# A change to a kernel

A Trainium2 kernel in raw Bass for eight cores. Each change is traced through the code before it is run; then its result is given, and at the end why.

## The inputs

From the reference program:

~~~python
D_MODEL = 1024
BATCH = 8
SEQ = 2048
DEPTH = 1
DEC_BATCH = 128
DEC_SEQ = 8
PAST_LEN = 16384
PAGE_SIZE = 128
MIX_DIM = D_MODEL
CONV_DIM = MIX_DIM // 2
CONV_HEADS = 8
CONV_W = 3
POOL_DIM = MIX_DIM - CONV_DIM
POOL_WINDOWS = (2, 4, 8, 16)
POOL_GROUPS = len(POOL_WINDOWS)
POOL_GDIM = POOL_DIM // POOL_GROUPS
POOL_HIST = max(POOL_WINDOWS) - 1
IN_DIM = 3 * CONV_DIM + POOL_DIM
D_FF = 2816
EPS = 1e-6
kernel_name = "hybrid_conv_pool_macaron_decode_step"
def setup_inputs(seed: int = 0) -> dict:
    key = jax.random.key(seed)
    ks = jax.random.split(key, 24)
    f = jnp.float32
    nrm = lambda k, shape, s: jax.random.normal(k, shape, f) * s
    return {
        "x_prompt": nrm(ks[0], (BATCH, SEQ, D_MODEL), 1.0),
        "x_sample": nrm(ks[1], (DEC_BATCH, DEC_SEQ, D_MODEL), 1.0),
        "state_conv": nrm(ks[2], (DEC_BATCH, CONV_W - 1, CONV_DIM), 0.5),
        "state_pool": nrm(ks[3], (DEC_BATCH, POOL_HIST, POOL_DIM), 1.0),
        "norm_ffn1": 1.0 + nrm(ks[4], (D_MODEL,), 0.05),
        "ffn1_gate": nrm(ks[5], (D_MODEL, D_FF), D_MODEL ** -0.5),
        "ffn1_up": nrm(ks[6], (D_MODEL, D_FF), D_MODEL ** -0.5),
        "ffn1_down": nrm(ks[7], (D_FF, D_MODEL), D_FF ** -0.5),
        "norm_mix": 1.0 + nrm(ks[8], (D_MODEL,), 0.05),
        "w_in": nrm(ks[9], (D_MODEL, IN_DIM), D_MODEL ** -0.5),
        "conv_w": nrm(ks[10], (CONV_W, CONV_DIM), CONV_W ** -0.5),
        "pool_w": nrm(ks[11], (POOL_GROUPS, POOL_GDIM, POOL_GDIM), POOL_GDIM ** -0.5),
        "pool_scale": 1.0 + nrm(ks[12], (POOL_DIM,), 0.05),
        "w_out": nrm(ks[13], (MIX_DIM, D_MODEL), MIX_DIM ** -0.5),
        "norm_ffn2": 1.0 + nrm(ks[14], (D_MODEL,), 0.05),
        "ffn2_gate": nrm(ks[15], (D_MODEL, D_FF), D_MODEL ** -0.5),
        "ffn2_up": nrm(ks[16], (D_MODEL, D_FF), D_MODEL ** -0.5),
        "ffn2_down": nrm(ks[17], (D_FF, D_MODEL), D_FF ** -0.5),
        "norm_final": 1.0 + nrm(ks[18], (D_MODEL,), 0.05),
    }
~~~

## The kernel

This version passes the check below. Parts that the changes do not touch are left out, as marked.

~~~python
import numpy as np
import concourse.bass as bass
import concourse.mybir as mybir
from concourse.bass_utils import run_bass_kernel_spmd
F32 = mybir.dt.float32
BF16 = mybir.dt.bfloat16
ALU = mybir.AluOpType
AF = mybir.ActivationFunctionType
NCORES = 8
D = 1024
DFF = 2816
KC = 8
TP = 2048
TS = 128
NT = 17
NTOK = TP + TS
SSEQ = 16
ST = 8
CONVD = 512
POOLD = 512
EPS = 1e-6
WINDOWS = (2, 4, 8, 16)
BLOCKS = {1: [[0, 1, 2, 3], [4, 5, 6, 7], [8, 9, 10, 11], [12, 13, 14, 15], [16, 17, 18], [19, 20, 21]],
          2: [[0, 1], [2, 3, 4, 5], [6, 7, 8, 9], [10, 11, 12, 13], [14, 15, 16, 17], [18, 19, 20, 21]]}
NRING = 6
NHP = 4
NFILL = 60
FILL_GAP = 250
ISSUE_GAP = 60
RATE = 285
FIRST_CUTS = [[((0, 1), (1, 2), (2, 3), (3, 4)), ((0, 2), (2, 3), (3, 4)), ((0, 2), (2, 4)), ((0, 2), (2, 4))],
              [((0, 1), (1, 2), (2, 4)), ((0, 2), (2, 4)), ((0, 2), (2, 4)), ((0, 2), (2, 4))]]
PE_TILES = 8
SAME_ENG_SYNC = True
MM = {512: 216, 256: 109, 128: 56}
# ... lines 36 to 38 left out
class Prog:
    ENGS = ("pe", "act", "dve", "pool", "sp")
    LAT = {"pe": 260, "act": 140, "dve": 150, "pool": 200, "sp": 100}
    def __init__(self):
        self.order = []
        self.byeng = {e: [] for e in self.ENGS}
        self.res = {}
    def op(self, eng, fn, reads=(), writes=(), dma=False, after=(), c=100, nbytes=0, chain=False, lazy=False, stop=False, idle=0):
        o = Op()
        o.lazy, o.stop = lazy, stop
        o.idle = FILL_GAP if lazy else idle
        o.chain = chain
        o.eng, o.fn, o.dma, o.sig = eng, fn, dma, False
        o.sem = None
        o.val = 0
        o.cost = c
        o.nbytes = nbytes
        o.extra_waits = []
        deps = set()
        for r in reads:
            st = self.res.get(r)
            if st is not None and st[0] is not None:
                deps.add(st[0])
        for w in writes:
            st = self.res.get(w)
            if st is not None:
                if st[0] is not None:
                    deps.add(st[0])
                deps.update(st[1])
        for r in reads:
            st = self.res.setdefault(r, [None, []])
            st[1].append(o)
        for w in writes:
            self.res[w] = [o, []]
        deps.update(after)
        deps.discard(o)
        o.deps = deps
        o.gidx = len(self.order)
        self.order.append(o)
        self.byeng[eng].append(o)
        return o
    def alias(self, new_ids, old_ids):
        acc = []
        for r in old_ids:
            st = self.res.get(r)
            if st is None:
                continue
            if st[0] is not None:
                acc.append(st[0])
            acc.extend(st[1])
        for n in new_ids:
            st = self.res.setdefault(n, [None, []])
            st[1].extend(acc)
    def schedule(self):
# ... lines 93 to 116 left out
        def release(o, us, w):
            for u in us:
                left[u] -= 1
                at[u] = max(at.get(u, 0.0), w + (self.LAT[u.eng] if (u.eng != o.eng or o.dma) else 30))
                if not left[u]:
                    ready[u.eng].append(u)
        while todo:
# ... lines 124 to 130 left out
            if o.stop:
                idle = [z for z in ready["pe"] if z.lazy]
                todo -= len(idle)
                for z in idle:
                    ready["pe"].remove(z)
                    self.order.remove(z)
            release(o, issued[o], free[e] - 30)
# ... lines 138 to 145 left out
    def finalize(self, nc, sems, dma_sems):
# ... lines 147 to 149 left out
        for o in self.order:
            best = {}
            dmadeps = []
            for d in o.deps:
                if d.dma:
                    dmadeps.append(d)
                    continue
                if (not o.dma) and d.eng == o.eng and (o.eng == "pe" or not SAME_ENG_SYNC):
                    continue
                cur = best.get(d.eng)
# ... lines 160 to 184 left out
    def emit_engine(self, e, eng):
        waited = {}
        for o in self.byeng[e]:
            ws = [(d.sem, d.val) for d in o.waits] + o.extra_waits
            for (s, v) in ws:
                if waited.get(s, 0) < v:
                    eng.wait_ge(s, v)
                    waited[s] = v
            ins = o.fn(eng)
            if o.sig and ins is not None:
                ins.then_inc(o.sem, 16 if o.dma else 1)
def act_c(n):
    return 165 + int(0.85 * n)
def dve_c(n):
    return 155 + int(1.045 * n)
def build_nc():
    nc = bass.Bass("TRN2", target_bir_lowering=False)
    P = Prog()
    def din(name, shape):
        return nc.dram_tensor(name, list(shape), F32, kind="ExternalInput").ap()
    def dout(name, shape):
        return nc.dram_tensor(name, list(shape), F32, kind="ExternalOutput").ap()
# ... lines 207 to 209 left out
    spl_d = din("spl", [128, 4 * SSEQ * 23])
    norm_ffn1 = din("norm_ffn1", [D])
    ffn1_gate = din("ffn1_gate", [22, 128, 1024])
    ffn1_up = din("ffn1_up", [22, 128, 1024])
# ... lines 214 to 216 left out
    chan = din("chan", [128, 16])
    pool_w = din("pool_w", [128, 512])
    w_out = din("w_out", [8, 128, 1024])
    norm_ffn2 = din("norm_ffn2", [D])
    ffn2_gate = din("ffn2_gate", [22, 128, 1024])
    ffn2_up = din("ffn2_up", [22, 128, 1024])
    ffn2_down = din("ffn2_down", [22, 128, 1024])
    norm_final = din("norm_final", [D])
    yp = dout("yp", [TP, D])
    ys = dout("ys", [TS, D])
    ncp = dout("ncp", [128, 8])
    npp = dout("npp", [128, 64])
    ncs = dout("ncs", [128, 4 * SSEQ * 10])
    nps = dout("nps", [128, 4 * SSEQ * 23])
    xres = nc.alloc_sbuf_tensor("xres", [128, NT, D], F32)
    hT = nc.alloc_sbuf_tensor("hT", [128, KC, NTOK], BF16)
    ring = nc.alloc_sbuf_tensor("ring", [128, NRING, 4096], BF16)
    SCR = nc.alloc_sbuf_tensor("scr", [128, 4096], F32)
    hp = nc.alloc_sbuf_tensor("hp", [128, NHP, D], BF16)
    junk = nc.alloc_sbuf_tensor("junk", [128, D], BF16)
    gbc = nc.alloc_sbuf_tensor("gbc", [128, 2, D], F32)
    wsum = nc.alloc_sbuf_tensor("wsum", [128, 4, 256], F32)
    idb = nc.alloc_sbuf_tensor("idb", [128, 128], BF16)
    stt = nc.alloc_sbuf_tensor("stt", [128, 32], F32)
    ones = SCR[0:1, 3424:3552]
    grow = wsum[0:1, :, :].rearrange("p a b -> p (a b)")
    nhalf = nc.alloc_sbuf_tensor("nhalf", [128, 1], F32)
    idf = SCR[:, 3552:3680]
    deps_t = nc.alloc_sbuf_tensor("deps_t", [128, 1], F32)
    cw = nc.alloc_sbuf_tensor("cw", [128, 16], F32)
    rc = nc.alloc_sbuf_tensor("rc", [128, 16], F32)
    poolw = nc.alloc_sbuf_tensor("poolw", [128, 4, 128], F32)
    poolb = SCR[:, 3296:3552].bitcast(BF16).rearrange("p (g t) -> p g t", g=4)
    pext = nc.alloc_sbuf_tensor("pext", [128, 4, 16 + 256], F32)
    vexts = nc.alloc_sbuf_tensor("vexts", [128, 4, SSEQ * 10], F32)
    pexts = nc.alloc_sbuf_tensor("pexts", [128, 4, SSEQ * 23], F32)
    aT = SCR[:, 0:2048].bitcast(BF16).rearrange("p (b j t) -> p b j t", b=2, j=4)
    sg = SCR[:, 2048:3072].rearrange("p (k t) -> p k t", k=2)
    mixT = SCR[:, 0:2048].bitcast(BF16).rearrange("p (b c t) -> p b c t", b=2, c=8)
    Csb = SCR[:, 2048:2304]
    tbuf = SCR[:, 2304:2560]
    Sa = SCR[:, 2560:2928]
    Sb = SCR[:, 2928:3296]
    Bsb = SCR[:, 3808:4064]
    iot = SCR[:, 3296:3424]
    vext = nc.alloc_sbuf_tensor("vext", [128, 2, 258], F32)
    vhalo = nc.alloc_sbuf_tensor("vhalo", [128, 4, 2], F32)
    Bsb2 = nc.alloc_sbuf_tensor("Bsb2", [128, 256], F32)
    tbuf2 = nc.alloc_sbuf_tensor("tbuf2", [128, 256], F32)
    FFN_SCR_IDS = [("aT", b, j, q) for b in range(2) for j in range(4) for q in range(4)] + [("sg", 0), ("sg", 1)]
    MIX_SCR_IDS = [("mixT", b, c) for b in range(2) for c in range(8)] + [("Csb",), ("Bsb",), ("tbuf",), ("Sa",), ("Sb",)]
    ps = [nc.alloc_psum_tensor("ps%d" % b, [128, 512], F32) for b in range(8)]
    def ring_gu(s):
        return ring[:, s, :].rearrange("p (j k f) -> p j k f", j=4, k=8)
    def ring_dn(s):
        return ring[:, s, :].rearrange("p (j d) -> p j d", j=4)
    P.op("pool", lambda e: e.iota(iot[:, :], [[1, 128]], base=0, channel_multiplier=-1,
                                  allow_small_or_imprecise_dtypes=True), writes=[("iot",)], c=250)
    P.op("dve", lambda e: e.tensor_single_scalar(out=idf[:, :], in_=iot[:, :], scalar=0.0, op=ALU.is_equal),
         reads=[("iot",)], writes=[("idf",)], c=230)
    ident = P.op("dve", lambda e: e.tensor_copy(out=idb[:, :], in_=idf[:, :]), reads=[("idf",)], writes=[("idb",)], c=230)
    P.op("pool", lambda e: e.memset(nhalf[:, :], -0.5), writes=[("nhalf",)], c=90)
    P.op("pool", lambda e: e.memset(deps_t[:, :], EPS), writes=[("deps_t",)], c=90)
    P.op("pool", lambda e: e.iota(rc[:, :], [[1, 16]], base=1, channel_multiplier=0,
                                  allow_small_or_imprecise_dtypes=True), writes=[("rc",)], c=150)
    P.op("dve", lambda e: e.reciprocal(out=rc[:, :], in_=rc[:, :]), reads=[("rc",)], writes=[("rc",)], c=240)
    P.op("act", lambda e: e.activation(out=stt[:, 31:32], in_=nhalf[:, :], func=AF.Silu),
         reads=[("nhalf",)], writes=[("warm",)], c=1500)
    def warm_up(e):
        ins = None
        for _ in range(4):
            ins = e.matmul(ps[5][:, 0:128], lhsT=idb[:, :], rhs=idb[:, :], start=True, stop=True)
        return ins
    ffn_w = {1: (ffn1_gate, ffn1_up, ffn1_down), 2: (ffn2_gate, ffn2_up, ffn2_down)}
    ffn_slots = {}
    mix_slots = {}
    def load_unit(W, c0, nb, slot, off=0, after=()):
        src = W[c0:c0 + nb].rearrange("j p f -> p j f")
        dst = ring[:, slot, off * 1024:(off + nb) * 1024].rearrange("p (j f) -> p j f", j=nb)
        return P.op("pool", lambda e: e.dma_start(out=dst, in_=src), dma=True,
                    writes=[("ring", slot, off + jj) for jj in range(nb)],
                    after=after, c=600 if nb == 1 else 900, nbytes=nb * 128 * 4096, chain=True,
                    idle=ISSUE_GAP if nb == 1 else 0)
    def load_ffn_part(f, b, pch, slot, off=0, after=()):
        blk = BLOCKS[f][b]
        op = load_unit(ffn_w[f]["gud".index(pch)], blk[0], len(blk), slot, off, after)
        ffn_slots[(f, b, pch)] = (slot, off)
        return op
    def load_ffn_block(f, b, slots, after=()):
        return [load_ffn_part(f, b, pch, slot, 0, after) for pch, slot in zip("gud", slots)][-1]
    def load_mix_units(names, after=()):
        for i, nm in enumerate(("C", "u", "B", "p", "o1", "o0")):
            if nm in names:
                mix_slots[nm] = i
                if nm in ("C", "u", "B", "p"):
                    load_unit(w_in, {"B": 0, "C": 1, "u": 2, "p": 3}[nm] * 4, 4, i, 0, after)
                else:
                    load_unit(w_out, int(nm[1]) * 4, 4, i, 0, after)
    first_ops = {}
    def load_first(pch, jj, after=()):
        i = "gud".index(pch)
        ffn_slots[(1, 0, pch)] = (i, 0)
        first_ops[(pch, jj)] = load_unit(ffn_w[1][i], jj, 1, i, jj, after)
    xload = {}
    def load_x(tt, after=(), eng="sp"):
        src = xp[tt * 128:(tt + 1) * 128, :] if tt < 16 else xs[:, :]
        xload[tt] = P.op(eng, lambda e: e.dma_start(out=xres[:, tt, :], in_=src),
                         writes=[("x", tt, 0), ("x", tt, 1)], dma=True, after=after, c=420 if eng == "sp" else 600, nbytes=128 * 4096, chain=True,
                         idle=0 if eng == "sp" else ISSUE_GAP)
    def load_gbc(i, g_ap):
        P.op("sp", lambda e: e.dma_start(out=gbc[:, i, :], in_=g_ap.partition_broadcast(128)),
             writes=[("gbc", i)], dma=True, c=420, nbytes=128 * 4096, chain=True)
# ... lines 329 to 331 left out
    def stat(k, j):
        return stt[:, k * 4 + j:k * 4 + j + 1]
    def nA1(tt, after=()):
        k = hp_cnt[0] % NHP
        hp_cnt[0] += 1
        hp_of[tt] = k
        P.op("act", lambda e: e.activation(out=junk[:, :], in_=xres[:, tt, :], func=AF.Square,
                                           scale=float(D) ** -0.5, accum_out=stat(k, 0)),
             reads=[("x", tt, 0), ("x", tt, 1)], writes=[("st", k), ("junk",)], c=1250, after=after)
    def nA2(tt):
        k = hp_of[tt]
        P.op("pool", lambda e: e.tensor_tensor(out=stat(k, 1), in0=stat(k, 0), in1=deps_t[:, :], op=ALU.add),
             reads=[("st", k), ("deps_t",)], writes=[("st", k)], c=290)
        P.op("pool", lambda e: e.tensor_tensor(out=stat(k, 2), in0=stat(k, 1), in1=nhalf[:, :], op=ALU.pow),
             reads=[("st", k), ("nhalf",)], writes=[("st", k)], c=600)
    def nA3(tt, gi):
        k = hp_of[tt]
        P.op("dve", lambda e: e.scalar_tensor_tensor(out=hp[:, k, :], in0=xres[:, tt, :], scalar=stat(k, 2),
                                                     in1=gbc[:, gi, :], op0=ALU.mult, op1=ALU.mult),
             reads=[("x", tt, 0), ("x", tt, 1), ("st", k), ("gbc", gi)], writes=[("hp", k)], c=1290)
    last_t = [None]
    def norm_B(tt):
        k = hp_of[tt]
        def transpose_dma(e):
            return e.dma_start_transpose(out=hT[:, :, tt * 128:(tt + 1) * 128], in_=hp[:, k, :])
        last_t[0] = P.op("sp", transpose_dma, reads=[("hp", k)], writes=[("hT", tt)], dma=True, c=1240, nbytes=262144)
    tb_cnt = [0]
    def norm_B_pe(tt):
        k = hp_of[tt]
        bank = (7, 6)[tb_cnt[0] % 2]
        tb_cnt[0] += 1
        pst = ps[bank][:, :].bitcast(BF16)
        def pe_fn(e):
            ins = None
            for kc in range(KC):
                ins = e.transpose(out=pst[:, kc * 128:(kc + 1) * 128], in_=hp[:, k, kc * 128:(kc + 1) * 128],
                                  identity=idb[:, :])
            return ins
        P.op("pe", pe_fn, reads=[("hp", k), ("idb",)], writes=[("ps", bank)], c=700)
        src = pst.rearrange("p (a b) -> p a b", a=KC)
        dst = hT[:, :, tt * 128:(tt + 1) * 128]
        if tb_cnt[0] % 2 == 1 or tt >= 4:
            P.op("act", lambda e: e.activation(out=dst, in_=src, func=AF.Copy),
                 reads=[("ps", bank)], writes=[("hT", tt)], c=1030)
        else:
            P.op("dve", lambda e: e.tensor_copy(out=dst, in_=src),
                 reads=[("ps", bank)], writes=[("hT", tt)], c=1230)
    def norm(tt, gi, pe=False):
        nA1(tt)
        nA2(tt)
        nA3(tt, gi)
        (norm_B_pe if pe else norm_B)(tt)
    load_x(0)
    P.op("act", lambda e: e.dma_start(out=grow[:, :], in_=norm_ffn1.rearrange("(o d) -> o d", o=1)),
         writes=[("grow",)], dma=True, c=420, nbytes=4096)
    P.op("pool", lambda e: e.memset(ones[:, :], 1.0), writes=[("ones",)], c=90)
    load_x(1)
    load_x(2)
    for h in range(2):
        P.op("pe", lambda e, h=h: e.matmul(ps[6 + h][:, 0:512], lhsT=ones[:, :], rhs=grow[:, h * 512:(h + 1) * 512],
                                           start=True, stop=True),
             reads=[("ones",), ("grow",)], writes=[("ps", 6 + h)], c=1890)
        P.op("dve", lambda e, h=h: e.tensor_copy(out=gbc[:, 0, h * 512:(h + 1) * 512], in_=ps[6 + h][:, 0:512]),
             reads=[("ps", 6 + h)], writes=[("gbc", 0)], c=690)
    load_first("g", 0, after=(ident,))
    load_first("u", 0)
    load_x(3, eng="pool")
    for tt in range(4):
        norm(tt, 0, pe=True)
    load_first("g", 1)
    load_first("u", 1)
    load_x(4, eng="pool")
    load_first("g", 2)
    load_first("u", 2)
    load_x(5, eng="pool")
    load_first("g", 3)
    load_first("u", 3)
    load_x(6, eng="pool")
# ... lines 410 to 414 left out
    load_x(8, after=(first_ops[("d",0)],))
    for tt in range(9, 12):
        load_x(tt)
    for i in range(NFILL):
        P.op("pe", warm_up, reads=[("idb",)], c=4 * (107 if i < 4 else 56), lazy=True)
    def load_late(gate):
        P.op("sp", lambda e: e.dma_start(out=cw[:, :], in_=chan[:, :]), writes=[("cw",)], dma=True, c=420, nbytes=8192, chain=True, after=(gate,))
        load_gbc(1, norm_mix)
        P.op("sp", lambda e: e.dma_start(out=pexts[:, :, :], in_=spl_d.rearrange("p (g e) -> p g e", g=4)),
             writes=[("pexts", gi) for gi in range(4)], dma=True, c=420, nbytes=750000, chain=True)
        P.op("sp", lambda e: e.dma_start(out=vexts[:, :, :], in_=sc_d.rearrange("p (g e) -> p g e", g=4)),
             writes=[("vexts", gi) for gi in range(4)], dma=True, c=420, nbytes=330000, chain=True)
        P.op("sp", lambda e: e.dma_start(out=poolw[:, :, :], in_=pool_w.rearrange("p (g d) -> p g d", g=4)),
             writes=[("poolw",)], dma=True, c=900, nbytes=262144, after=(gate,))
    def merge(a, b):
        out = []
        na, nb_ = len(a), len(b)
        ia = ib = 0
        while ia < na or ib < nb_:
            if ib >= nb_ or (ia < na and ia * nb_ <= ib * na):
                out.append(a[ia])
                ia += 1
            else:
                out.append(b[ib])
                ib += 1
        return out
    FG = [(g * 512, 512, [4 * g + i for i in range(4)]) for g in range(4)] + [(TP, TS, [16])]
    FGL = [(0, 512, [0, 1, 2, 3]), (512, 512, [4, 5, 6, 7]), (1024, 512, [8, 9, 10, 11]),
# ... lines 443 to 448 left out
    def ffn_GU_ops(f, b, grp, buf, off=0, hold=99):
        blk = BLOCKS[f][b]
        tok0, N, tiles = grp
        gs, us = ffn_slots[(f, b, "g")], ffn_slots[(f, b, "u")]
        outl = []
        for jj in range(len(blk)):
            def emit(jj=jj):
                c = gu_cnt[0]
                gu_cnt[0] += 1
                gb, ub, sk = c % 2, 2 + c % 2, c % 2
                hreads = [("hT", tt) for tt in tiles]
                def mk(slot, bank):
                    def pe_fn(e):
                        ins = None
                        for kc in range(KC):
                            ins = e.matmul(ps[bank][:, 0:N], lhsT=ring_gu(slot[0])[:, slot[1] + jj, kc, :],
                                           rhs=hT[:, kc, tok0:tok0 + N], start=(kc == 0), stop=(kc == KC - 1))
                        return ins
                    return pe_fn
                aids = [("aT", buf, jj, q) for q in range(off // 128, (off + N) // 128)]
                P.op("pe", mk(gs, gb), reads=[("ring", gs[0], gs[1] + jj)] + hreads,
                     writes=[("ps", gb)], c=8 * MM[N], after=(d_last[0],) if jj >= hold else ())
                P.op("pe", mk(us, ub), reads=[("ring", us[0], us[1] + jj)] + hreads,
                     writes=[("ps", ub)], c=8 * MM[N])
                silu[0] = P.op("act", lambda e: e.activation(out=sg[:, sk, 0:N], in_=ps[gb][:, 0:N], func=AF.Silu),
                     reads=[("ps", gb)], writes=[("sg", sk)], c=act_c(N))
                prod[0] = P.op("dve", lambda e: e.tensor_tensor(out=aT[:, buf, jj, off:off + N], in0=sg[:, sk, 0:N],
                                                      in1=ps[ub][:, 0:N], op=ALU.mult),
                     reads=[("sg", sk), ("ps", ub)], writes=aids, c=dve_c(N))
            outl.append(emit)
        return outl
    def ffn_D_ops(f, b, grp, buf):
        nb = len(BLOCKS[f][b])
        tok0, N, tiles = grp
        ds, do = ffn_slots[(f, b, "d")]
        outl = []
        for ti, tt in enumerate(tiles):
            for dh in range(2):
                def emit(ti=ti, tt=tt, dh=dh):
                    db = 4 + d_cnt[0] % (3 if (f, b) == (1, 0) else 4)
                    d_cnt[0] += 1
                    def pe_fn(e):
                        ins = None
                        for jj in range(nb):
                            ins = e.matmul(ps[db][:, 0:512], lhsT=aT[:, buf, jj, ti * 128:(ti + 1) * 128],
                                           rhs=ring_dn(ds)[:, do + jj, dh * 512:(dh + 1) * 512],
                                           start=(jj == 0), stop=(jj == nb - 1))
                        return ins
                    d_last[0] = P.op("pe", pe_fn, reads=[("ring", ds, do + jj) for jj in range(nb)] + [("aT", buf, jj, ti) for jj in range(nb)],
                         writes=[("ps", db)], c=nb * 216, stop=(f, b) == (1, 0))
                    xs_ = xres[:, tt, dh * 512:(dh + 1) * 512]
                    P.op("dve", lambda e: e.scalar_tensor_tensor(out=xs_, in0=ps[db][:, 0:512], scalar=0.5,
                                                                 in1=xs_, op0=ALU.mult, op1=ALU.add),
                         reads=[("ps", db), ("x", tt, dh)], writes=[("x", tt, dh)], c=690)
                outl.append(emit)
        return outl
    def interleave(a, b):
        na, nb_ = len(a), len(b)
        ia = ib = 0
        while ia < na or ib < nb_:
            if ia < na:
                a[ia]()
                ia += 1
            while ib < nb_ and (ia >= na or ib * na < ia * nb_):
                b[ib]()
                ib += 1
# ... lines 515 to 524 left out
                      for jj in range(len(BLOCKS[1][0])) for lo, hi in cuts[jj]]
            else:
                gu = ffn_GU_ops(f, b, g, idx % 2, hold=2 if last is not None and idx == len(items) - 1 else 99)
            dd = ffn_D_ops(f, *prev) if prev is not None else []
            if last is not None and idx == len(items) - 1:
                for u in gu[:2] + dd + gu[2:]:
                    u()
            else:
                interleave(gu, dd)
            if b not in started:
                started.add(b)
                block_start(b)
            if prev is not None and prev[0] == 5:
                post(prev[1])
            prev = (b, g, idx % 2)
        if last is not None:
            last(f, *prev)
            return
        for emit in ffn_D_ops(f, *prev):
            emit()
        post(prev[1])
    MIX_ORDER = [0, 1, 2, 3, 4, 5, 6, 8, 7]
    cv_cnt = [0]
    def psh(h):
        return ps[h][:, 0:256]
    def mix_geom(g):
        if g == 8:
            return dict(sample=True, tok0=TP, N=TS, tiles=[16], S=SSEQ, T=ST, Hp=15)
        return dict(sample=False, tok0=g * 256, N=256, tiles=[2 * g, 2 * g + 1], S=1, T=256, Hp=16)
    last_win = [None]
    def win_mm(G, nm, col, h):
        slot = mix_slots[nm]
        N, tok0 = G["N"], G["tok0"]
        def pe_fn(e):
            ins = None
            for kc in range(KC):
                ins = e.matmul(psh(h)[:, 0:N], lhsT=ring_gu(slot)[:, col, kc, :],
                               rhs=hT[:, kc, tok0:tok0 + N], start=(kc == 0), stop=(kc == KC - 1))
            return ins
        last_win[0] = P.op("pe", pe_fn, reads=[("ring", slot, col)] + [("hT", tt) for tt in G["tiles"]], writes=[("ps", h)],
             c=8 * MM[N])
    pool_ctx = {}
    def mix_pool_win(g, after=()):
        G = mix_geom(g)
        sample, N, S, T, Hp = G["sample"], G["N"], G["S"], G["T"], G["Hp"]
        def v3(ap):
            return ap.rearrange("p (s t) -> p s t", s=S)
        PB = (4, 7)
        for pr in range(2):
            bank = PB[pr]
            slot = mix_slots["p"]
            def pe_fn(e, pr=pr, bank=bank, slot=slot):
                ins = None
                for gi in (2 * pr, 2 * pr + 1):
                    for kc in range(KC):
                        ins = e.matmul(ps[bank][:, (gi % 2) * 256:(gi % 2) * 256 + N],
                                       lhsT=ring_gu(slot)[:, gi, kc, :],
                                       rhs=hT[:, kc, G["tok0"]:G["tok0"] + N], start=(kc == 0), stop=(kc == KC - 1))
                return ins
            P.op("pe", pe_fn, reads=[("ring", slot, 2 * pr), ("ring", slot, 2 * pr + 1)] + [("hT", tt) for tt in G["tiles"]],
                 writes=[("ps", bank)],
                 c=16 * MM[N], after=after)
        for gi in range(4):
            w = WINDOWS[gi]
            pbank = PB[gi // 2]
            pcol = (gi % 2) * 256
            if sample:
                pe_ = pexts[:, gi, :].rearrange("p (s e) -> p s e", s=SSEQ)
                pid = ("pexts", gi)
            else:
                pe_ = pext[:, gi, :].rearrange("p (s e) -> p s e", s=1)
                pid = ("pext", gi)
                if g == 0:
                    P.op("dve", lambda e, pe_=pe_: e.memset(pe_[:, :, 0:16], 0.0), writes=[pid], c=100)
            L = Hp + T
            P.op("act", lambda e, pe_=pe_, pbank=pbank, pcol=pcol: e.activation(
                out=pe_[:, :, Hp:Hp + T], in_=v3(ps[pbank][:, pcol:pcol + N]), func=AF.Copy),
                reads=[("ps", pbank), pid], writes=[pid], c=act_c(N))
            sa3 = Sa[:, 0:S * L].rearrange("p (s e) -> p s e", s=S)
            sb3 = Sb[:, 0:S * L].rearrange("p (s e) -> p s e", s=S)
            fin3 = wsum[:, gi, 0:N].rearrange("p (s t) -> p s t", s=S)
            fid = ("F", gi)
            steps = []
            lo, sh = 0, 1
            while sh < w:
                steps.append((lo + sh, sh))
                lo, sh = lo + sh, sh * 2
            cur, curid = pe_, pid
            bufs = [(sa3, ("Sa",)), (sb3, ("Sb",))]
            for si, (nlo, shf) in enumerate(steps):
                lastst = (si == len(steps) - 1)
                if lastst:
                    P.op("pool", lambda e, cur=cur, fin3=fin3, shf=shf, L=L: e.tensor_tensor(
                        out=fin3, in0=cur[:, :, Hp:L], in1=cur[:, :, Hp - shf:L - shf], op=ALU.add),
                        reads=[curid], writes=[fid], c=660)
                else:
                    dst, dstid = bufs[si % 2]
                    P.op("pool", lambda e, cur=cur, dst=dst, nlo=nlo, shf=shf, L=L: e.tensor_tensor(
                        out=dst[:, :, nlo:L], in0=cur[:, :, nlo:L], in1=cur[:, :, nlo - shf:L - shf], op=ALU.add),
                        reads=[curid], writes=[dstid], c=700)
                    cur, curid = dst, dstid
            pool_ctx[(g, gi)] = (fin3, fid, pe_, pid)
    def mix_pool_fin(g):
        G = mix_geom(g)
        mb = MIX_ORDER.index(g) % 2
        sample, N, S, T, Hp = G["sample"], G["N"], G["S"], G["T"], G["Hp"]
        def v3(ap):
            return ap.rearrange("p (s t) -> p s t", s=S)
        for gi in range(4):
            w = WINDOWS[gi]
            fin3, fid, pe_, pid = pool_ctx.pop((g, gi))
            P.op("dve", lambda e, fin3=fin3, pe_=pe_, w=w, gi=gi: e.scalar_tensor_tensor(
                out=v3(mixT[:, mb, 4 + gi, 0:N]), in0=fin3, scalar=1.0 / w, in1=pe_[:, :, Hp:Hp + T],
                op0=ALU.mult, op1=ALU.subtract),
                reads=[fid, pid], writes=[("mixT", mb, 4 + gi)], c=420)
            if (not sample) and g == 0 and w > 1:
                P.op("dve", lambda e, fin3=fin3, w=w: e.tensor_tensor(
                    out=fin3[:, 0, 0:w - 1], in0=fin3[:, 0, 0:w - 1], in1=rc[:, 0:w - 1], op=ALU.mult),
                    reads=[fid, ("rc",)], writes=[fid], c=150)
                P.op("dve", lambda e, fin3=fin3, pe_=pe_, w=w, gi=gi: e.tensor_tensor(
                    out=mixT[:, mb, 4 + gi, 0:w - 1], in0=fin3[:, 0, 0:w - 1], in1=pe_[:, 0, Hp:Hp + w - 1],
                    op=ALU.subtract),
                    reads=[fid, pid, ("mixT", mb, 4 + gi)], writes=[("mixT", mb, 4 + gi)], c=150)
            if not sample:
                P.op("act", lambda e, pe_=pe_: e.activation(out=pe_[:, :, 0:16], in_=pe_[:, :, T:T + 16],
                                                            func=AF.Copy),
                     reads=[pid], writes=[pid], c=220)
    def mix_conv(g, i):
        G = mix_geom(g)
        sample, N, S, T = G["sample"], G["N"], G["S"], G["T"]
        mb = MIX_ORDER.index(g) % 2
        Hc = 2
        def v3(ap):
            return ap.rearrange("p (s t) -> p s t", s=S)
        cc = cv_cnt[0] // 3
        Bb, Bid = (Bsb, ("Bsb",)) if cc % 2 == 0 else (Bsb2[:, :], ("Bsb2",))
        tb, tid = (tbuf, ("tbuf",)) if cc % 2 == 0 else (tbuf2[:, :], ("tbuf2",))
        if sample:
            ve = vexts[:, i, :].rearrange("p (s e) -> p s e", s=SSEQ)
            vid = ("vexts", i)
        else:
            ve = vext[:, cc % 2, :].rearrange("p (s e) -> p s e", s=1)
            vid = ("vext", cc % 2)
            hid = ("vhalo", i)
            if g == 0:
                P.op("dve", lambda e, i=i: e.memset(vhalo[:, i, :], 0.0), writes=[hid], c=100)
            P.op("act", lambda e, ve=ve, i=i: e.activation(out=ve[:, 0, 0:2], in_=vhalo[:, i, :], func=AF.Copy),
                 reads=[hid], writes=[vid], c=200)
        hA = cv_cnt[0] % 4
        hB = (cv_cnt[0] + 1) % 4
        hC = (cv_cnt[0] + 2) % 4
        cv_cnt[0] += 3
        win_mm(G, "C", i, hA)
        win_mm(G, "u", i, hB)
        win_mm(G, "B", i, hC)
        P.op("act", lambda e, hA=hA: e.activation(out=Csb[:, 0:N], in_=psh(hA)[:, 0:N], func=AF.Copy),
             reads=[("ps", hA)], writes=[("Csb",)], c=act_c(N))
        P.op("dve", lambda e, ve=ve, hB=hB: e.tensor_tensor(out=ve[:, :, Hc:Hc + T], in0=v3(Csb[:, 0:N]),
                                                            in1=v3(psh(hB)[:, 0:N]), op=ALU.mult),
             reads=[("Csb",), ("ps", hB), vid], writes=[vid], c=dve_c(N))
        P.op("act", lambda e, hC=hC, Bb=Bb: e.activation(out=Bb[:, 0:N], in_=psh(hC)[:, 0:N], func=AF.Copy),
             reads=[("ps", hC)], writes=[Bid], c=act_c(N))
        P.op("act", lambda e, ve=ve, i=i, tb=tb: e.activation(out=v3(tb[:, 0:N]), in_=ve[:, :, 2:2 + T], func=AF.Copy,
                                                              scale=cw[:, i * 3 + 2:i * 3 + 3]),
             reads=[vid, ("cw",)], writes=[tid], c=act_c(N) + 110)
        for k in (1, 0):
            P.op("dve", lambda e, ve=ve, i=i, k=k, tb=tb: e.scalar_tensor_tensor(
                out=v3(tb[:, 0:N]), in0=ve[:, :, k:k + T], scalar=cw[:, i * 3 + k:i * 3 + k + 1],
                in1=v3(tb[:, 0:N]), op0=ALU.mult, op1=ALU.add),
                reads=[vid, ("cw",), tid], writes=[tid], c=560)
        P.op("dve", lambda e, i=i, tb=tb, Bb=Bb: e.tensor_tensor(out=mixT[:, mb, i, 0:N], in0=tb[:, 0:N],
                                                                 in1=Bb[:, 0:N], op=ALU.mult),
             reads=[tid, Bid], writes=[("mixT", mb, i)], c=535)
        if not sample:
            P.op("act", lambda e, ve=ve, i=i: e.activation(out=vhalo[:, i, :], in_=ve[:, 0, T:T + 2], func=AF.Copy),
                 reads=[vid], writes=[hid], c=190)
    def fold_scale():
        for gi in range(4):
            P.op("act", lambda e, gi=gi: e.activation(out=poolb[:, gi, :], in_=poolw[:, gi, :], func=AF.Copy,
                                                      scale=cw[:, 12 + gi:13 + gi]),
                 reads=[("poolw",), ("cw",)], writes=[("poolb", gi)], c=act_c(128) + 90)
    def fold_pool(gi):
        slot = mix_slots["o1"]
        for dh in range(2):
            P.op("pe", lambda e, dh=dh: e.matmul(
                ps[5 + dh][:, 0:512], lhsT=poolb[:, gi, :], rhs=ring_dn(slot)[:, gi, dh * 512:(dh + 1) * 512],
                start=True, stop=True),
                reads=[("poolb", gi), ("ring", slot, gi)], writes=[("ps", 5 + dh)], c=216, after=(last_win[0],))
        for dh in range(2):
            P.op("act", lambda e, dh=dh: e.activation(
                out=ring_dn(slot)[:, gi, dh * 512:(dh + 1) * 512], in_=ps[5 + dh][:, 0:512], func=AF.Copy),
                reads=[("ps", 5 + dh)], writes=[("ring", slot, gi)], c=act_c(512))
    def mix_wout(g, after=()):
        G = mix_geom(g)
        mb = MIX_ORDER.index(g) % 2
        for ti, tt in enumerate(G["tiles"]):
            for dh in range(2):
                ob = (5, 6, 4, 7)[2 * ti + dh]
                def pe_fn(e, ti=ti, dh=dh, ob=ob):
                    ins = None
                    for c in range(8):
                        slot = mix_slots["o%d" % (c // 4)]
                        ins = e.matmul(ps[ob][:, 0:512], lhsT=mixT[:, mb, c, ti * 128:(ti + 1) * 128],
                                       rhs=ring_dn(slot)[:, c % 4, dh * 512:(dh + 1) * 512],
                                       start=(c == 0), stop=(c == 7))
                    return ins
                P.op("pe", pe_fn, reads=[("ring", mix_slots["o%d" % h], j) for h in range(2) for j in range(4)] +
                     [("mixT", mb, c) for c in range(8)], writes=[("ps", ob)], c=8 * 216, after=after)
                xs_ = xres[:, tt, dh * 512:(dh + 1) * 512]
                P.op("dve", lambda e, xs_=xs_, ob=ob: e.tensor_tensor(out=xs_, in0=ps[ob][:, 0:512], in1=xs_,
                                                                      op=ALU.add),
                     reads=[("ps", ob), ("x", tt, dh)], writes=[("x", tt, dh)], c=690)
    out_dmas = []
    def state_out(dst, src, ids):
        out_dmas.append(P.op("sp", lambda e: e.dma_start(out=dst, in_=src), reads=ids, dma=True, c=420, nbytes=100000))
    def finish_tile(tt):
        nA1(tt, (silu[0],) if tt == 15 else ())
        if tt in (13, 14, 15):
            i = tt % 2
            if tt == 13:
                P.alias([("xs", 0, 0), ("xs", 0, 1)], [("gbc", 0)])
                P.alias([("xs", 1, 0), ("xs", 1, 1)], [("F", gi) for gi in range(4)])
            buf = gbc[:, 0, :] if i == 0 else wsum[:, :, :].rearrange("p a b -> p (a b)")
            for q in range(2):
                P.op("dve" if tt == 15 else "pool", lambda e, q=q: e.tensor_tensor(
                    out=buf[:, q * 512:(q + 1) * 512], in0=xres[:, tt, q * 512:(q + 1) * 512],
                    in1=gbc[:, 1, q * 512:(q + 1) * 512], op=ALU.mult),
# ... lines 752 to 756 left out
    def finish_out(tt, after=()):
        k = hp_of[tt]
        if tt in (13, 14, 15):
            i = tt % 2
            buf = gbc[:, 0, :] if i == 0 else wsum[:, :, :].rearrange("p a b -> p (a b)")
            if tt == 15:
                P.op("dve", lambda e: e.tensor_scalar(out=xres[:, tt, :], in0=buf, scalar1=stat(k, 2), scalar2=None, op0=ALU.mult),
                     reads=[("st", k), ("xs", i, 0), ("xs", i, 1)], writes=[("x", tt, 0), ("x", tt, 1)], c=620, after=after)
            else:
                P.op("act", lambda e: e.activation(out=xres[:, tt, :], in_=buf, func=AF.Copy, scale=stat(k, 2)),
                     reads=[("st", k), ("xs", i, 0), ("xs", i, 1)], writes=[("x", tt, 0), ("x", tt, 1)], c=1050, after=after)
        else:
            P.op("dve", lambda e: e.scalar_tensor_tensor(out=xres[:, tt, :], in0=xres[:, tt, :], scalar=stat(k, 2),
                                                         in1=gbc[:, 1, :], op0=ALU.mult, op1=ALU.mult),
                 reads=[("st", k), ("gbc", 1)], writes=[("x", tt, 0), ("x", tt, 1)], c=1290, after=after)
# ... lines 772 to 774 left out
    def finish_last(f, b, grp, buf):
        nb = len(BLOCKS[f][b])
        tt = grp[2][0]
        ds, do = ffn_slots[(f, b, "d")]
        pieces = ((0, 512, 6), (512, 256, 7), (768, 256, 4))
        st = stt[:, 16:24]
        P.alias([("xl", i) for i in range(3)], [("x", tt, 0), ("x", tt, 1)])
        P.alias([("xg", 1)], [("xs", 0, 0), ("xs", 0, 1)])
        evicts = []
        def part(e, c0, n, bank, jjs):
            ins = None
            for jj in jjs:
                ins = e.matmul(ps[bank][:, 0:n], lhsT=aT[:, buf, jj, 0:128], rhs=ring_dn(ds)[:, do + jj, c0:c0 + n],
                               start=(jj == 0), stop=(jj == nb - 1))
            return ins
        def down(c0, n, bank, jjs, after):
            return P.op("pe", lambda e: part(e, c0, n, bank, jjs), reads=[("ring", ds, do + jj) for jj in jjs] +
                        [("aT", buf, jj, 0) for jj in jjs], writes=[("ps", bank)], after=after, c=len(jjs) * MM[n])
        early = [down(c0, n, bank, range(0, nb - 2), ()) for c0, n, bank in pieces]
        before = tuple(early)
        for i, (c0, n, bank) in enumerate(pieces):
            before = (down(c0, n, bank, range(nb - 2, nb), before),)
            xs_ = xres[:, tt, c0:c0 + n]
            evicts.append(P.op("dve", lambda e, xs_=xs_, n=n, bank=bank: e.scalar_tensor_tensor(
                out=xs_, in0=ps[bank][:, 0:n], scalar=0.5, in1=xs_, op0=ALU.mult, op1=ALU.add),
                reads=[("ps", bank), ("xl", i)], writes=[("xl", i)], c=dve_c(n)))
            if i != 1:
                j, c1 = i // 2, 512 * (i // 2)
                square = P.op("act", lambda e, j=j, c1=c1: e.activation(out=junk[:, 0:512], in_=xres[:, tt, c1:c1 + 512], func=AF.Square,
                                                               scale=float(D) ** -0.5, accum_out=st[:, j:j + 1]),
                     reads=[("xl", i), ("xl", (0, 0, 1)[i])], writes=[("sl", j), ("junk",)], c=act_c(512) + 190)
        finish_out(15, (evicts[-1],))
        P.op("dve", lambda e: e.tensor_tensor(out=gbc[:, 0, 512:1024], in0=xres[:, tt, 512:1024],
                                              in1=gbc[:, 1, 512:1024], op=ALU.mult),
             reads=[("xl", 1), ("xl", 2), ("gbc", 1)], writes=[("xg", 1)], c=535)
        P.op("dve", lambda e: e.scalar_tensor_tensor(out=st[:, 4:5], in0=st[:, 0:1], scalar=EPS, in1=st[:, 1:2],
                                                     op0=ALU.add, op1=ALU.add),
             reads=[("sl", 0), ("sl", 1)], writes=[("sl", 4)], c=100)
        P.op("pool", lambda e: e.tensor_tensor(out=st[:, 6:7], in0=st[:, 4:5], in1=nhalf[:, :], op=ALU.pow),
             reads=[("sl", 4), ("nhalf",)], writes=[("sl", 6)], c=600)
        P.op("dve", lambda e: e.scalar_tensor_tensor(out=xres[:, tt, 0:512], in0=xres[:, tt, 0:512], scalar=st[:, 6:7],
                                                     in1=gbc[:, 1, 0:512], op0=ALU.mult, op1=ALU.mult),
             reads=[("sl", 6), ("gbc", 1), ("xl", 0)], writes=[("xl", 0)], c=680)
        P.op("act", lambda e: e.activation(out=xres[:, tt, 512:1024], in_=gbc[:, 0, 512:1024], func=AF.Copy,
                                           scale=st[:, 6:7]),
             reads=[("sl", 6), ("xg", 1)], writes=[("xl", 1), ("xl", 2)], c=act_c(512))
        out_dmas.append(P.op("sp", lambda e: e.dma_start(out=ys[:, 0:512], in_=xres[:, tt, 0:512]),
                             reads=[("xl", 0)], dma=True, c=420, nbytes=128 * 2048))
        out_dmas.append(P.op("act", lambda e: e.dma_start(out=ys[:, 512:1024], in_=xres[:, tt, 512:1024]),
                             reads=[("xl", 1), ("xl", 2)], dma=True, c=420, nbytes=128 * 2048))
    P.alias([("F", gi) for gi in range(4)], [("grow",)])
    P.alias([("poolb", gi) for gi in range(4)], [("iot",), ("ones",)])
    pre1 = {}
    for g in range(1, len(FG)):
        pre1[(0, g - 1)] = [lambda tt=tt: norm(tt, 0, pe=tt < PE_TILES) for tt in FG[g][2]]
    def load_rest():
        for tt in range(12, NT):
            load_x(tt, after=(last_t[0],) if tt == 12 else ())
    pre1[(0, 1)].append(load_rest)
    def slots1(b):
        return (3, 4, 5) if b % 2 else (0, 1, 2)
    def block_start1(b):
        if b == 0:
            load_late(load_ffn_block(1, 1, slots1(1), after=(last_t[0],)))
        elif b < 5:
            load_ffn_block(1, b + 1, slots1(b + 1))
        else:
            load_mix_units(["C", "u", "B"])
    pre1[(0, len(FG) - 1)] = [lambda: block_start1(0)]
    late = [12, 13, 14, 15, 16]
    run_ffn(1, FG, FG, pre1, lambda g: [norm(tt, 1) for tt in g[2] if tt not in late], lambda b: block_start1(b) if b else None)
    load_gbc(0, norm_ffn2)
    load_mix_units(["p", "o1", "o0"])
    P.alias(MIX_SCR_IDS, FFN_SCR_IDS)
    def slots2(b):
        return (1, 2, 4) if b % 2 else (3, 0, 5)
    for gi_, g in enumerate(MIX_ORDER):
        before = MIX_ORDER[gi_ - 1] if gi_ else None
        final = gi_ == len(MIX_ORDER) - 1
        if gi_ == 0:
            fold_scale()
            for i in range(4):
                mix_conv(g, i)
            mix_pool_win(g, (last_win[0],))
            mix_pool_fin(g)
            continue
        if final:
            mix_pool_win(g)
            load_ffn_part(2, 0, "g", 3, 0)
            load_ffn_part(2, 0, "u", 3, 2)
        if gi_ == 1:
            fold_pool(0)
        mix_conv(g, 0)
        if gi_ == 1:
            fold_pool(1)
        if not final:
            mix_pool_win(g)
        mix_conv(g, 1)
        if gi_ == 1:
# ... lines 874 to 876 left out
            mix_pool_fin(g)
            mix_conv(g, 3)
        mix_wout(before, (last_win[0],) if gi_ == 1 else ())
        for tt in mix_geom(before)["tiles"]:
            norm(tt, 0)
        if gi_ != 1:
            mix_pool_fin(g)
            mix_conv(g, 2)
            mix_conv(g, 3)
        if gi_ in (1, 2, 3):
            for tt in late[:2]:
                norm(tt, 1)
            del late[:2]
        if g == 8:
            state_out(ncs.rearrange("p (g e) -> p g e", g=4), vexts[:, :, :], [("vexts", i) for i in range(4)])
            state_out(nps.rearrange("p (g e) -> p g e", g=4), pexts[:, :, :], [("pexts", i) for i in range(4)])
    load_ffn_part(2, 0, "d", 0)
    mix_wout(7)
    for tt in mix_geom(7)["tiles"]:
        norm(tt, 0)
    state_out(ncp[:, :], vhalo[:, :, :].rearrange("p g e -> p (g e)"), [("vhalo", i) for i in range(4)])
    state_out(npp.rearrange("p (g e) -> p g e", g=4), pext[:, :, 0:16], [("pext", gi) for gi in range(4)])
    load_gbc(1, norm_final)
    P.alias(FFN_SCR_IDS, MIX_SCR_IDS)
    def block_start2(b):
        if b == 0:
            load_ffn_block(2, 1, slots2(1), after=(last_t[0],))
        elif b < 5:
            load_ffn_block(2, b + 1, slots2(b + 1))
    run_ffn(2, FG, FGL, {}, lambda g: [finish_tile(tt) for tt in g[2]], block_start2, last=finish_last)
    P.schedule()
    fin = P.op("sp", lambda e: None)
    fin.deps = set(out_dmas)
    from contextlib import ExitStack
    with ExitStack() as es:
        sems = {e: es.enter_context(nc.semaphore("sem_" + e)) for e in Prog.ENGS}
        dma_sems = {
            "pool": [es.enter_context(nc.semaphore("dq_pool%d" % i)) for i in range(24)],
            "sp": [es.enter_context(nc.semaphore("dq_sp%d" % i)) for i in range(32)],
            "act": [es.enter_context(nc.semaphore("dq_act%d" % i)) for i in range(2)], "pe": [], "dve": [],
        }
        P.finalize(nc, sems, dma_sems)
        block = es.enter_context(nc.Block())
        @block.sync
        def _(e):
            P.emit_engine("sp", e)
        @block.gpsimd
        def _(e):
            P.emit_engine("pool", e)
        @block.scalar
        def _(e):
            P.emit_engine("act", e)
        @block.vector
        def _(e):
            P.emit_engine("dve", e)
        @block.tensor
        def _(e):
            P.emit_engine("pe", e)
    return nc
_NC_CACHE = {}
def kernel(x_prompt, x_sample, state_conv, state_pool,
           norm_ffn1, ffn1_gate, ffn1_up, ffn1_down,
           norm_mix, w_in, conv_w, pool_w, pool_scale, w_out,
           norm_ffn2, ffn2_gate, ffn2_up, ffn2_down, norm_final):
    f32 = lambda a: np.ascontiguousarray(np.asarray(a, dtype=np.float32))
    x_prompt, x_sample, state_conv, state_pool = map(f32, (x_prompt, x_sample, state_conv, state_pool))
    def by_column(w):
        w = f32(w)
        return np.ascontiguousarray(w.reshape(KC, 128, w.shape[1] // 128, 128).transpose(2, 1, 0, 3)).reshape(-1, 128, D)
    def by_row(w):
        return f32(w).reshape(-1, 128, D)
    chan = np.concatenate([f32(conv_w).reshape(3, 4, 128).transpose(2, 1, 0).reshape(128, 12),
                           f32(pool_scale).reshape(4, 128).T], axis=1)
    shared = dict(norm_ffn1=f32(norm_ffn1), ffn1_gate=by_column(ffn1_gate), ffn1_up=by_column(ffn1_up),
                  ffn1_down=by_row(ffn1_down),
                  norm_mix=f32(norm_mix), w_in=by_column(w_in), chan=f32(chan),
# ... lines 953 to 955 left out
    def by_channel(s, width):
        s = s.reshape(SSEQ, -1, 4, 128).transpose(3, 2, 0, 1)
        s = np.pad(s, ((0, 0), (0, 0), (0, 0), (0, width - s.shape[3])))
        return np.ascontiguousarray(s).reshape(128, 4 * SSEQ * width)
# ... lines 960 to 984 left out
~~~

## The check

Each version is built for the chip and then run in the instruction-level simulator with its race detector on. The run must end, and the outputs must be finite and agree with the reference within bounds. A version can fail by a data race, a semaphore race, a deadlock, NaN or inf, wrong values, a read of memory that it has not written, or a refusal by the build. The simulator fills memory that was never written with NaN and refuses most reads of bytes that still belong to an earlier tile. The race detector takes semaphore waits and drains, with what follows from them, as order. Queue order serves between TensorE's matmuls and transposes, except in the row-tile case below; on another engine it does not order a compute instruction's write after an earlier compute instruction's read, whatever the distance. It also counts as data races, when nothing orders them, two engines on one PSUM bank and 32-partition quadrant, reads included; two matmuls from different row tiles of one tiling mode into one bank and quadrant; and two Pool instructions in which different Q7 cores both read or both write the same 16 partitions, the cores being counted from each operand's start partition. A wait on an engine's compute instruction covers its earlier compute instructions. Most reads of SBUF or PSUM bytes last written under another tensor's name are refused, padding included.

## Change 1, to the kernel above

~~~diff
--- before.py
+++ after.py
@@ -546,7 +546,7 @@
     MIX_ORDER = [0, 1, 2, 3, 4, 5, 6, 8, 7]
     cv_cnt = [0]
     def psh(h):
-        return ps[h][:, 0:256]
+        return ps[h % 4][:, 256 * (h // 4):256 * (h // 4) + 256]
     def mix_geom(g):
         if g == 8:
             return dict(sample=True, tok0=TP, N=TS, tiles=[16], S=SSEQ, T=ST, Hp=15)
@@ -561,7 +561,7 @@
                 ins = e.matmul(psh(h)[:, 0:N], lhsT=ring_gu(slot)[:, col, kc, :],
                                rhs=hT[:, kc, tok0:tok0 + N], start=(kc == 0), stop=(kc == KC - 1))
             return ins
-        last_win[0] = P.op("pe", pe_fn, reads=[("ring", slot, col)] + [("hT", tt) for tt in G["tiles"]], writes=[("ps", h)],
+        last_win[0] = P.op("pe", pe_fn, reads=[("ring", slot, col)] + [("hT", tt) for tt in G["tiles"]], writes=[("psh", h)],
              c=8 * MM[N])
     pool_ctx = {}
     def mix_pool_win(g, after=()):
@@ -670,20 +670,20 @@
                 P.op("dve", lambda e, i=i: e.memset(vhalo[:, i, :], 0.0), writes=[hid], c=100)
             P.op("act", lambda e, ve=ve, i=i: e.activation(out=ve[:, 0, 0:2], in_=vhalo[:, i, :], func=AF.Copy),
                  reads=[hid], writes=[vid], c=200)
-        hA = cv_cnt[0] % 4
-        hB = (cv_cnt[0] + 1) % 4
-        hC = (cv_cnt[0] + 2) % 4
+        hA = cv_cnt[0] % 8
+        hB = (cv_cnt[0] + 1) % 8
+        hC = (cv_cnt[0] + 2) % 8
         cv_cnt[0] += 3
         win_mm(G, "C", i, hA)
         win_mm(G, "u", i, hB)
         win_mm(G, "B", i, hC)
         P.op("act", lambda e, hA=hA: e.activation(out=Csb[:, 0:N], in_=psh(hA)[:, 0:N], func=AF.Copy),
-             reads=[("ps", hA)], writes=[("Csb",)], c=act_c(N))
+             reads=[("psh", hA)], writes=[("Csb",)], c=act_c(N))
         P.op("dve", lambda e, ve=ve, hB=hB: e.tensor_tensor(out=ve[:, :, Hc:Hc + T], in0=v3(Csb[:, 0:N]),
                                                             in1=v3(psh(hB)[:, 0:N]), op=ALU.mult),
-             reads=[("Csb",), ("ps", hB), vid], writes=[vid], c=dve_c(N))
+             reads=[("Csb",), ("psh", hB), vid], writes=[vid], c=dve_c(N))
         P.op("act", lambda e, hC=hC, Bb=Bb: e.activation(out=Bb[:, 0:N], in_=psh(hC)[:, 0:N], func=AF.Copy),
-             reads=[("ps", hC)], writes=[Bid], c=act_c(N))
+             reads=[("psh", hC)], writes=[Bid], c=act_c(N))
         P.op("act", lambda e, ve=ve, i=i, tb=tb: e.activation(out=v3(tb[:, 0:N]), in_=ve[:, :, 2:2 + T], func=AF.Copy,
                                                               scale=cw[:, i * 3 + 2:i * 3 + 3]),
              reads=[vid, ("cw",)], writes=[tid], c=act_c(N) + 110)
@@ -846,6 +846,7 @@
     load_gbc(0, norm_ffn2)
     load_mix_units(["p", "o1", "o0"])
     P.alias(MIX_SCR_IDS, FFN_SCR_IDS)
+    P.alias([("psh", h) for h in range(8)], [("ps", b) for b in range(4)])
     def slots2(b):
         return (1, 2, 4) if b % 2 else (3, 0, 5)
     for gi_, g in enumerate(MIX_ORDER):
@@ -898,6 +899,7 @@
     state_out(npp.rearrange("p (g e) -> p g e", g=4), pext[:, :, 0:16], [("pext", gi) for gi in range(4)])
     load_gbc(1, norm_final)
     P.alias(FFN_SCR_IDS, MIX_SCR_IDS)
+    P.alias([("ps", b) for b in range(4)], [("psh", h) for h in range(8)])
     def block_start2(b):
         if b == 0:
             load_ffn_block(2, 1, slots2(1), after=(last_t[0],))
~~~

### Trace

1. The hunks in order.
- `psh(h)` changes from bank `h`, columns 0:256, to bank `h % 4`, columns `256*(h//4)` to `+256`. Slots 0..7 now lie on PSUM banks 0..3, two per 2 KiB bank.
- `win_mm` now writes the id `("psh", h)` in place of `("ps", h)`.
- In `mix_conv`, `hA`, `hB`, `hC` go modulo 8. The two ACT copies and the DVE multiply read `("psh", h)`.
- Before the mix loop, `P.alias` hands the accessors of `("ps", 0..3)` to all eight `("psh", h)`.
- After the mix phase, the reverse alias hands the accessors of `("psh", 0..7)` to `("ps", 0..3)`.

2. Shapes. Slot 7 is `ps[3][:, 256:512]`, fp32, 1 KiB from byte 1024 to byte 2048, inside the bank. `psh(h)[:, 0:N]` has N = 256 or 128. A matmul output of 256 columns stays in one bank. The ACT and DVE reads from PSUM are legal, and the DVE multiply still has one PSUM input beside `Csb` in SBUF. No allocation grows. This closes.

3. Accumulation bits. Each `win_mm` group runs `start=(kc == 0)` to `stop=(kc == KC - 1)` inside one `pe_fn`, so eight matmuls are issued contiguously and no other group opens between them. The Trainium skill's PSUM page says that `first_mm` clears bits and not data over the whole 2 KiB bank in the written quadrants. A group in slot 4 therefore clears the bits of slot 0 in bank 0, but slot 0's sum is complete and its data stay. The values survive.

4. Slots by hand. `cv_cnt` rises by 3 per `mix_conv`.
- Call 0: slots 0, 1, 2 (banks 0, 1, 2).
- Call 1: slots 3, 4, 5 (banks 3, 0, 1).
- Call 2: slots 6, 7, 0 (banks 2, 3, 0).
- Call 3: slots 1, 2, 3 (banks 1, 2, 3).
- Call 4: slots 4, 5, 6; call 5: slots 7, 0, 1; and so on with period 8.
Nine groups of four calls give 36 calls, and the last call has `cv_cnt` 105, slots 1, 2, 3.

5. Question: what orders the PE write of slot 4 (call 1, "u", bank 0) against the ACT read of slot 0 (call 0, "C", bank 0)? `op` builds dependencies from ids and `after` only. The write of `("psh", 4)` finds `res[("psh", 4)]` with the aliased list of FFN accessors of `("ps", 0..3)`. The reader of `("psh", 0)` is a `mix_conv` op, created after the alias, and is registered under `("psh", 0)` alone. No edge joins them. In the old code the second user of bank 0 wrote `("ps", 0)` and depended on that reader.

6. Could another dependency give the order indirectly? The PE op for slot 4 reads `("ring", slot, 1)` and `hT` tiles; these are loads and transposes from earlier, unrelated to the ACT copy into `Csb`. Its `after` is empty. PE is in order, so any wait carried by earlier PE ops also covers it. Before it come C, u, B of call 0 and C of call 1, writing slots 0, 1, 2, 3, each with first-use dependencies on FFN accessors. None waits on the copy of slot 0. `schedule` is partly left out and may reorder ready work, including interleaved late FFN or normalisation PE work, but the order it picks creates no semaphore wait by itself, and its simulated costs are no order for the detector.

7. Other direction: the ACT copy of slot 0 waits for PE's write of slot 0 only. It may run while PE is writing slot 3 or slot 4. By costs, "C" of call 0 ends at time t; the ACT copy starts about 140 later and lasts `act_c(256)` = 382. PE's next groups last 8*109 = 872 each, so slot 4 starts about three groups later, at t + 2616. That copy usually finishes first in time, but no semaphore says so. The DVE read of slot 1 (bank 1) faces PE's slot 5 likewise, three groups later.

8. Could a wait on a later ACT instruction cover it? A PE op that waits for a later ACT compute op would cover the copy, since a wait on an engine's compute instruction covers its earlier compute instructions. In the first mix group (g = 0), the four `mix_conv` calls have no PE op between them that needs their ACT outputs; `mix_pool_win(g, (last_win[0],))` comes after all twelve window matmuls and writes banks 4 and 7. The first reuse of a slot is slot 0 in call 2 ("B"), the ninth window group. It depends on the slot 0 reader. Slot 4 in call 1 is the fifth group, ahead of that unless the schedule reorders calls.

9. Could reordering always save it? Slots 0 to 7 are eight first uses on four banks. For each pair (h, h+4) one write comes after the other's write. The first slot reuse is the ninth group in program order, so a covering wait must come from something unrelated. `norm(tt, 1)` for `late` tiles uses `norm_B`, a DMA transpose from SP, not a PE op; a PE op reading such an `hT` tile could inherit ACT order through `nA1`, but call 1 with g = 0 reads `hT` tiles 0 and 1, whose transposes come from the FFN's `post` callbacks. They were created without dependency on `mix_conv`. So the pair stays unordered.

10. Later trips. In call 2, "C" writes slot 6 (bank 2) against ACT's read of slot 2 into `Bsb`, and "u" writes slot 7 (bank 3) against the ACT read of slot 3. Again ids differ. In steady state, slot h is written eight groups after its last use, while its bank partner was used four groups ago. A PE wait for the reader of eight groups ago covers nothing of the reader four groups ago, unless engine order happens to. Thus the fault recurs, including PE on slot 4's half while ACT or DVE reads slot 0's half. The bytes are disjoint, but the Trainium skill's PSUM page counts two engines on one bank and quadrant as a collision even at disjoint columns, and the stated detector does too.

11. Phase edges. At entry every `psh` id inherits all readers and writers of banks 0..3; at exit every `ps` id inherits all `psh` accessors. `alias` appends at `setdefault` entries, and write dependencies include that list, so the edges hold. `mix_pool_win`, `fold_pool` and `mix_wout` use banks 4 to 7 only. No cycle arises: every edge points to an earlier-created op. Semaphore numbering is partly left out in `finalize`, but the change adds only ordinary dependencies.

12. Weighing. Values would be right if timing is kind, nothing deadlocks, and both aliases hold. What fails is tracking halves of a bank as independent resources: PE writing slot h+4 has no wait on the ACT or DVE read of slot h in the same bank, on all 128 partitions. The first such pair is the fifth window group against the first `Csb` copy. The forecast is a PSUM bank conflict reported as a data race.

Verdict before the run: it fails with a data race (chance of passing: 4 in 100).

### Result

The version failed with a data race.

~~~text
PsumBankConflict: PSUM bank conflict (core 0): PE WRITE(ps0) and the earlier Activation READ(ps0) both use PSUM bank 0, partitions 0-31, and nothing orders them: the earlier instruction is Activation instruction #166 and engine PE is only synchronized with Activation instructions through #165.
Prior Instruction I-1528 : ACT Activation out=[dt.float32@scr_set+2048:[[4096, 128], [1, 256]]] in=[dt.float32@ps0_set:[[512, 128], [1, 256]], 0, 1, 0] func=ActivationFunctionType.Copy  update:S[sem_act]++1
Current Instruction I-8406 :  PE Matmult out=[dt.float32@ps0_set+256:[[512, 128], [1, 256]]] in=[dt.bfloat16@hT_set:[[17408, 128], [1, 256]], dt.bfloat16@ring_set+5120:[[24576, 128], [1, 128]]] start_tensor_calc=True stop_tensor_calc=False tile_size=(128, 128) tile_position=(0, 0) 
~~~

## Why change 1 failed

Another version passed the same check. Against the failing version (the hunks that bear on the fault; 3 others are left out):

~~~diff
--- before.py
+++ after.py
@@ -546,7 +548,7 @@
     MIX_ORDER = [0, 1, 2, 3, 4, 5, 6, 8, 7]
     cv_cnt = [0]
     def psh(h):
-        return ps[h % 4][:, 256 * (h // 4):256 * (h // 4) + 256]
+        return ps[h][:, 0:256]
     def mix_geom(g):
         if g == 8:
             return dict(sample=True, tok0=TP, N=TS, tiles=[16], S=SSEQ, T=ST, Hp=15)
@@ -561,7 +563,7 @@
                 ins = e.matmul(psh(h)[:, 0:N], lhsT=ring_gu(slot)[:, col, kc, :],
                                rhs=hT[:, kc, tok0:tok0 + N], start=(kc == 0), stop=(kc == KC - 1))
             return ins
-        last_win[0] = P.op("pe", pe_fn, reads=[("ring", slot, col)] + [("hT", tt) for tt in G["tiles"]], writes=[("psh", h)],
+        last_win[0] = P.op("pe", pe_fn, reads=[("ring", slot, col)] + [("hT", tt) for tt in G["tiles"]], writes=[("ps", h)],
              c=8 * MM[N])
     pool_ctx = {}
     def mix_pool_win(g, after=()):
@@ -670,20 +672,20 @@
                 P.op("dve", lambda e, i=i: e.memset(vhalo[:, i, :], 0.0), writes=[hid], c=100)
             P.op("act", lambda e, ve=ve, i=i: e.activation(out=ve[:, 0, 0:2], in_=vhalo[:, i, :], func=AF.Copy),
                  reads=[hid], writes=[vid], c=200)
-        hA = cv_cnt[0] % 8
-        hB = (cv_cnt[0] + 1) % 8
-        hC = (cv_cnt[0] + 2) % 8
+        hA = cv_cnt[0] % 4
+        hB = (cv_cnt[0] + 1) % 4
+        hC = (cv_cnt[0] + 2) % 4
         cv_cnt[0] += 3
         win_mm(G, "C", i, hA)
         win_mm(G, "u", i, hB)
         win_mm(G, "B", i, hC)
         P.op("act", lambda e, hA=hA: e.activation(out=Csb[:, 0:N], in_=psh(hA)[:, 0:N], func=AF.Copy),
-             reads=[("psh", hA)], writes=[("Csb",)], c=act_c(N))
+             reads=[("ps", hA)], writes=[("Csb",)], c=act_c(N))
         P.op("dve", lambda e, ve=ve, hB=hB: e.tensor_tensor(out=ve[:, :, Hc:Hc + T], in0=v3(Csb[:, 0:N]),
                                                             in1=v3(psh(hB)[:, 0:N]), op=ALU.mult),
-             reads=[("Csb",), ("psh", hB), vid], writes=[vid], c=dve_c(N))
+             reads=[("Csb",), ("ps", hB), vid], writes=[vid], c=dve_c(N))
         P.op("act", lambda e, hC=hC, Bb=Bb: e.activation(out=Bb[:, 0:N], in_=psh(hC)[:, 0:N], func=AF.Copy),
-             reads=[("psh", hC)], writes=[Bid], c=act_c(N))
+             reads=[("ps", hC)], writes=[Bid], c=act_c(N))
         P.op("act", lambda e, ve=ve, i=i, tb=tb: e.activation(out=v3(tb[:, 0:N]), in_=ve[:, :, 2:2 + T], func=AF.Copy,
                                                               scale=cw[:, i * 3 + 2:i * 3 + 3]),
              reads=[vid, ("cw",)], writes=[tid], c=act_c(N) + 110)
@@ -846,7 +848,6 @@
     load_gbc(0, norm_ffn2)
     load_mix_units(["p", "o1", "o0"])
     P.alias(MIX_SCR_IDS, FFN_SCR_IDS)
-    P.alias([("psh", h) for h in range(8)], [("ps", b) for b in range(4)])
     def slots2(b):
         return (1, 2, 4) if b % 2 else (3, 0, 5)
     for gi_, g in enumerate(MIX_ORDER):
@@ -899,7 +900,6 @@
     state_out(npp.rearrange("p (g e) -> p g e", g=4), pext[:, :, 0:16], [("pext", gi) for gi in range(4)])
     load_gbc(1, norm_final)
     P.alias(FFN_SCR_IDS, MIX_SCR_IDS)
-    P.alias([("ps", b) for b in range(4)], [("psh", h) for h in range(8)])
     def block_start2(b):
         if b == 0:
             load_ffn_block(2, 1, slots2(1), after=(last_t[0],))
~~~

`psh(h)` in the failing version puts slots `h` and `h + 4` into one bank, but `win_mm` and the readers track them as separate ids `("psh", h)`. `op` joins instructions through ids and `after` alone, and `win_mm` passes no `after`.

With `cv_cnt` 0 the first `mix_conv` uses slots 0, 1, 2; with 3 the next uses 3, 4, 5. Its "u" group writes slot 4, which is `ps[0]` columns 256 to 511. The message agrees: output `ps0_set+256`, weights at `ring_set+5120` = 4096 + 1024, that is unit "u" (`mix_slots` 1), column 1. The earlier instruction is the copy from `ps0_set` to `scr_set+2048`, which is `Csb`. It is Activation instruction #166; PE is synchronized only through #165.

The deciding rule is the checker's, two engines on one bank and quadrant, and the skill's PSUM page states the same hazard for disjoint columns.

The repair restores `ps[h][:, 0:256]`, `% 4` and `("ps", h)` for writer and readers, and drops both aliases. The fifth group again writes `("ps", 0)` and depends on the copy's read. This adds a real semaphore order, so it cures the fault. The 3 hunks left out are stated not to bear on the fault; they are not printed and cannot be checked here.

A chip is exposed too: overlap raises `PSUM_COLLISION` and corrupts reads, though only if the accesses coincide. The kernel's own costs place them apart; not run on a chip.

The trace in hindsight. The forecast was right and named the very pair in the message. Step 5 decided it, with steps 6, 8 and 9 excluding an indirect wait. False words:
- Step 5, "registered under `("psh", 0)` alone": the copy also writes `("Csb",)`. No PE op touches that id, so the finding stands.
- Step 7, "waits for PE's write of slot 0 only": the copy also writes `("Csb",)`, which `P.alias(MIX_SCR_IDS, FFN_SCR_IDS)` ties to the FFN accessors of the scratch. Those are earlier ops, so this does not order it against the slot 4 write.
- Step 11, "inherits all readers and writers": `alias` takes the latest writer, the readers since it, and what earlier aliases appended.

The slots, the 36 calls, 872, 382 and t + 2616 recount correctly. Step 6's remark on reordered PE work was a guess about the left-out `schedule`; the result settles that no wait covered the copy. Step 10's recurrence in later calls was not run, and `mix_wout` waits may cover some pairs.

To carry over. When PSUM banks are split into halves to gain slots, check that the dependency ids still follow the bank, so that a TensorE write to one half waits for the ACT or DVE read of the other half.
